# A change to a kernel

A Trainium2 kernel in raw Bass. Each change is traced through the code before it is run; then its result is given, and at the end why.

## The inputs

From the reference program:

~~~python
D_MODEL = 1024
BATCH = 1
SEQ = 512
DEPTH = 1
GRID_W = 64
D_A = D_MODEL
A_BLOCKS = 16
A_BW = D_A // A_BLOCKS
CONV_W = 4
RG_C = 8.0
N_HEADS = 16
HEAD_DIM = 64
D_B = N_HEADS * HEAD_DIM
WIN_R = 8
WIN_C = 16
IN_SPLITS = (D_A, D_A, D_B, D_B, D_B, D_B, D_MODEL, D_MODEL)
IN_COLS = sum(IN_SPLITS)
EPS = 1e-6
DEPTH_2 = 2
HEAD_DIM_2 = 128
N_MEM_TOK = 256
MEM_HEADS = 4
MEM_W = MEM_HEADS * HEAD_DIM_2
A_GROUPS = ((128, 1), (512, 4), (2048, 16))
N_A_GROUPS = len(A_GROUPS)
A_HEADS = 8
A_W = A_HEADS * HEAD_DIM_2
B_Q_HEADS = 8
B_KV_HEADS = 2
B_GROUP = B_Q_HEADS // B_KV_HEADS
B_W = B_Q_HEADS * HEAD_DIM_2
B_KV_W = B_KV_HEADS * HEAD_DIM_2
MIX_W = A_W
BRANCH_W = MIX_W + MEM_W
IN_A = 3 * N_A_GROUPS * A_W + MEM_W + BRANCH_W
IN_B = B_W + 2 * B_KV_W + MEM_W + BRANCH_W
ROPE_THETA = 500000.0
ROT_DIM_A = HEAD_DIM_2 // 4
AXIAL_THETA = 10000.0
Q_BLOCK = 128
N_A = (DEPTH_2 + 1) // 2
N_B = DEPTH_2 // 2
_drawn_inputs = setup_inputs
def setup_inputs(seed=0):
    out = dict(first_inputs(seed))
    for name, value in second_inputs(seed + 1).items():
        if name != "x":
            out[name + "_2"] = value
    return out
def setup_inputs(seed=0):
    import zlib
    import numpy as np
    out = dict(_drawn_inputs(seed))
    spreads = {}
    factors = {'g_pre': 3.185,
     'b_r_f': 8.0,
     'b_i_f': 8.0,
     'b_r_b': 8.0,
     'b_i_b': 8.0,
     'rpb': 8.0,
     'norm_g_2': 8.0,
     'mem_norm_g_2': 8.0,
     'mem_qn_g_2': 8.0,
     'mem_kn_g_2': 8.0,
     'qn_a_2': 8.0,
     'kn_a_2': 8.0,
     'qn_b_2': 8.0,
     'kn_b_2': 8.0}
    for name, (base, spread) in spreads.items():
        noise = np.random.default_rng([zlib.crc32(name.encode()), seed]).standard_normal(out[name].shape)
        drawn = base * np.exp(spread * noise) if base else spread * noise
        out[name] = __import__('jax').numpy.asarray(drawn.astype(out[name].dtype))
    for name, factor in factors.items():
        out[name] = (out[name] * factor).astype(out[name].dtype)
    return out
~~~

## The kernel

This version passes the check below. Parts that the changes do not touch are left out, as marked.

~~~python
from contextlib import ExitStack
import numpy as np
import concourse.bass as bass
from concourse import mybir
F32 = mybir.dt.float32
F32R = mybir.dt.float32r
ALU = mybir.AluOpType
ACT = mybir.ActivationFunctionType
AX_X = mybir.AxisListType.X
P = 128
SEQ = 512
D = 1024
KT = D // P
GRID_W, ROWS = 64, 8
# ... lines 15 to 17 left out
MASKED = -1e30
LOWEST = -3e38
RG_C = 8.0
RG_STEPS = 5
SETUP_ABS, SETUP_SILU = 3, 6
N_MEM = 256
HD = 128
MEM_HEADS = 4
MEM_W = MEM_HEADS * HD
A_GROUPS = 3
A_HEADS = 8
B_HEADS = 8
B_KV = 2
BRANCH = D + MEM_W
YT = BRANCH // P
HALF = YT // 2
# ... lines 34 to 44 left out
        self.n, self.base, self.per = n, dict(base), per
    def number(self, c, k, i):
        per = self.per.get(c, 0)
        return self.base[c] + k + (i * per if per else 0)
    def half(self, c, k, i):
        per = self.per.get(c, 0)
        return (self.base[c] + k) // 2 + (i * (per // 2) if per else 0)
    def parity(self, c, k):
        return (self.base[c] + k) % 2
# ... lines 54 to 57 left out
        self.eng, self.sem, self.per, self.base, self.k = eng, sem, per, 0, 0
    def begin(self, number):
        self.base, self.k = number * self.per, 0
    def at(self, number, k):
        self.base, self.k = number * self.per, k
# ... lines 63 to 65 left out
    def link(self, ins):
        self.step(ins)
        self.eng.wait_ge(self.sem, self.base + self.k)
    def end(self):
        assert self.k == self.per, (self.k, self.per)
def need(eng, sem, value):
    if not isinstance(value, int) or value > 0:
        eng.wait_ge(sem, value)
class Strip:
    def __init__(self, kind, w, col, acts, g, b, n=SEQ, par=0, sub=0, k0=0, kn=KT, qk=None, rp=None, sil=None, v=None,
                 q1=None, t=None, x=None):
        self.kind, self.w, self.col, self.acts, self.g, self.b, self.n = kind, w, col, acts, g, b, n
        self.par, self.sub, self.k0, self.kn = par, sub, k0, kn
        self.qk, self.rp, self.sil, self.v, self.q1, self.t, self.x = qk, rp, sil, v, q1, t, x
        self.first, self.last = k0 == 0, True
        self.prev = None
        self.middle = []
class Unit:
    def __init__(self, kind, lag, par, sub, u, pt0, pt1, o, first, last, yprev, ready, idx=0, mu=0, t=0):
        self.kind, self.lag, self.par, self.sub, self.u, self.pt0, self.pt1 = kind, lag, par, sub, u, pt0, pt1
        self.o, self.first, self.last, self.idx, self.mu, self.t = o, first, last, idx, mu, t
        self.yprev = yprev
        self.ready = ready
        self.groups, self.width = {"n": (4, 256), "a": (1, 768), "b": (2, 512), "m": (4, 256)}[kind]
def two_block_kernel(nc, xT, memT, vecs, w_c, w_in, gate_w, rpb, mask1, w_pa, w_pb, w_o, w_mem_kv, w_in_a,
                     w_in_b, w_out, mask_a, rope_a, rope_b, ident_d, out):
    ctx = ExitStack()
    with ctx:
        def sb(name, shape, dt=F32, scope=ctx):
            return scope.enter_context(nc.sbuf_tensor(name, shape, dt))
        def sem(name):
            return ctx.enter_context(nc.semaphore(name))
# ... lines 98 to 100 left out
        h_hi = sb("h_hi", [P, KT, SEQ], F32R)
        h_lo = sb("h_lo", [P, KT, SEQ], F32R)
        vec = sb("vec", [P, NVEC])
        silu_c = sb("silu_c", [P, KT])
        mod = sb("mod", [P, 24])
        g_scale = sb("g_scale", [P, KT])
# ... lines 107 to 111 left out
        ones = sb("ones", [P, P])
        eps = sb("eps", [P, 1])
        sq = sb("sq", [P, SEQ])
        acc = sb("acc", [P, SEQ])
# ... lines 116 to 121 left out
        eb = sb("eb", [P, SEQ])
# ... lines 123 to 130 stand in the diff
        ya_lo = sb("ya_lo", [P, KT, SEQ], F32R, b1)
# ... lines 132 to 138 left out
        k1 = [sb(f"k1_{s}", [P, SEQ + P], F32, b1a) for s in range(2)]
        v1 = [sb(f"v1_{s}", [P, 5, P], F32, b1a) for s in range(2)]
        vt1 = sb("vt1", [P, SEQ + P], F32, b1a)
        xa = sb("xa", [P, SEQ + 3], F32, b1a)
        xc = [sb(f"xc{s}", [P, SEQ], F32, b1a) for s in range(2)]
        gw = [sb(f"gw{s}", [P, 4, P], F32, b1a) for s in range(2)]
# ... lines 145 to 157 left out
        x2 = sb("x2", [P, KT, SEQ])
# ... lines 159 to 164 left out
        km = sb("km", [P, 2, MEM_HEADS, N_MEM])
        vm = sb("vm", [P, 2, N_MEM // P, MEM_W])
        rope_cos = sb("rope_cos", [P, SEQ])
        rope_sin = sb("rope_sin", [P, SEQ])
        rt = sb("rt", [P, SEQ])
        ru = sb("ru", [P, SEQ])
        vt2 = [sb(f"vt2_{s}", [P, SEQ]) for s in range(2)]
        b2a = ExitStack()
        q2 = [[sb(f"q2_{s}_{g}", [P, SEQ], F32, b2a) for g in range(A_GROUPS)] for s in range(2)]
        k2 = [sb(f"k2_{g}", [P, SEQ], F32, b2a) for g in range(A_GROUPS)]
# ... lines 175 to 186 stand in the diff
        vb2 = [sb(f"vb2_{s}", [P, 4, P], F32, b2b) for s in range(2)]
        b2b.close()
# ... lines 189 to 192 left out
        ps_s = psum("ps_s", 1024)
        ps_t = psum("ps_t", 1024)
# ... lines 195 to 208 stand in the diff
            "fsquared", "facc", "fsummed", "flogged", "frstd", "fscaled", "fnormed", "h_hi_ready", "h_lo_ready"))
        qk1_ready, vt_ready, comb_ready = sem("qk1_ready"), sem("vt_ready"), sem("comb_ready")
        scored, masked, maxed, exped, inverted, probs_ready = (sem(x) for x in (
            "scored", "masked", "maxed", "exped", "inverted", "probs_ready"))
        transposed, t_out0, t_out1, o_ready = (sem(x) for x in ("transposed", "t_out0", "t_out1", "o_ready"))
        silu_exp, silu_steps, silu_ready, gate_tanh = (sem(x) for x in (
            "silu_exp", "silu_steps", "silu_ready", "gate_tanh"))
        xa_ready, conv_steps, conv_ready = sem("xa_ready"), sem("conv_steps"), sem("conv_ready")
        rg_gates, rg_tanh, rg_steps, rg_decay, rg_root, rg_ix, h_sum = (sem(x) for x in (
            "rg_gates", "rg_tanh", "rg_steps", "rg_decay", "rg_root", "rg_ix", "h_sum"))
        y_ready, y_hi_ready, y_lo_ready = sem("y_ready"), sem("y_hi_ready"), sem("y_lo_ready")
# ... lines 220 to 227 stand in the diff
        def col_of(t, k):
            return t[:, k:k + 1] if isinstance(k, int) else t[:, bass.ds(k, 1)]
        def tile_of(t, k):
            return t[:, k, :] if isinstance(k, int) else t[:, bass.ds(k, 1), :].rearrange("p a m -> p (a m)")
        def rows(w):
# ... lines 233 to 239 stand in the diff
            return lambda i: base + i * P
        def step_block1():
            ticks = []
            for s in range(2):
                lag, g, w = s == 0, 6 * s, rows(w_in)
# ... lines 245 to 251 left out
                    (Strip("k1", w, tile2(3 * D, s), H, g + 1, g + 1, par=s, q1=2 * s + 1),
                     [("turn", units[0]), ("scores", units[1])]),
                    (Strip("v1", w, tile2(4 * D, s), H, g + 2, g + 2, par=s, v=s),
                     [("values", units[0]), ("turn", units[1]), ("gates", dict(prev, d=0))]),
                    (Strip("xa", w, tile2(0, s), H, g + 3, g + 3, par=s, t=s),
                     [("values", units[1]), ("turn_v1", dict(cur, pt0=3 * s, pt1=3 * s, v=s)),
                      ("gates", dict(prev, d=1)), ("out_b", dict(prev, y=2 * (s - 1))), ("decay", prev)]),
# ... lines 259 to 264 left out
        def step_merge():
            w = rows(w_in)
            return [(Strip("sigmoid", w, tile1(6 * D), H, 0, 0, par=0, sil=0), []),
                    (Strip("pa", rows(w_pa), tile1(0), (ya_hi, ya_lo), 1, 1, t=0, sil=0), []),
# ... lines 269 to 279 stand in the diff
                lag = s == 0
# ... lines 281 to 358 left out
                q = Strip("head", w, tile1(s * KT // B_KV * P), H, 2 * s, 2 * s, par=("qb", s), sub=("gq", 3), qk=s,
                          rp=s)
# ... lines 361 to 368 left out
        phases = {}
        before = None
        def add(name, n, per, ticks, peel_last=False):
            nonlocal counts, before
            ph = Phase(n, counts, per)
            ph.ticks, ph.before, ph.peel_last = ticks, before, peel_last
            last = None
            for strip, _ in ticks:
# ... lines 377 to 389 stand in the diff
        add("a_out", KT // 2, dict(g=4, b=2, x=2), step_out(0, "x_add"))
# ... lines 391 to 427 left out
        def run(eng, ph, do_strip, do_hook):
            def step(i, late=True, tail=False, final=False):
                def do(hooks):
                    for name, what in hooks:
                        lag = what["lag"] if isinstance(what, dict) else what.lag
                        if not (lag and not late) and not (tail and not lag):
                            do_hook(ph, name, what, i)
                for strip, hooks in ph.ticks:
                    if strip is not None and not tail:
                        do_strip(ph, strip, i, final and strip in (ph.ticks[-2][0], ph.ticks[-1][0]),
                                 lambda strip=strip: do(strip.middle))
                    elif strip is not None:
                        do(strip.middle)
                    do(hooks)
            step(0, late=False)
            looped = ph.n - 1 if ph.peel_last else ph.n
            if looped > 1:
                with eng.Fori(1, looped) as i:
                    step(i)
            if ph.peel_last:
                step(ph.n - 1, final=ph is phases["b_out"])
            step(ph.n, tail=True)
# ... lines 450 to 457 stand in the diff
                return k2[what[1]][:, :]
# ... lines 459 to 466 left out
        def y_slot(ph, what, i):
            if "head" in what:
                return what["head"][0] + what["head"][1] + i
            return what["slot"] + what["base"] if "slot" in what else \
# ... lines 471 to 486 stand in the diff
                s = ph.parity("g", st.g)
                need(sp, lo_ready, ph.number("g", st.g - 1, i))
                sp.sem_inc(load_begun, 1)
# ... lines 490 to 507 stand in the diff
            sp.dma_start(rope_sin[:, :], rope_b[1]).then_inc(rope_in, 16)
            for name in ("b_kv", "b", "b_mem", "b_out"):
                run(sp, phases[name], load_strip, hook)
            for k in range(KT):
                sp.wait_ge(x_tile, phases["b_out"].base["x"] + k + 1)
                sp.dma_start(out[k * P:(k + 1) * P, :], x2[:, k, :]).then_inc(stored, 16)
# ... lines 514 to 527 stand in the diff
            def sum_head(ph, st, i):
                pe_n = ph.number("qk", st.qk, i)
                need(pe, squared, pe_n + 1)
                pe.matmul(ps_n[:, 0:st.n], ones[:, :], sq[:, 0:st.n], start=True, stop=True).then_inc(summed, 1)
# ... lines 532 to 618 left out
            def turn_values(ph, what, i, src, tiles):
                need(pe, vt_ready, ph.number("v", what["v"] + 1, i))
                need(pe, t_out0, ph.number("pt0", what["pt0"], i))
                if tiles > 4:
                    need(pe, t_out1, ph.number("pt1", what["pt1"], i))
                for c in range(tiles):
                    tr = pe.transpose(ps_t[:, P * c:P * c + P], src[:, P * c:P * c + P], ident[:, :])
                tr.then_inc(transposed, 1)
            def hook(ph, name, what, i):
# ... lines 628 to 633 left out
                elif name == "turn_v1":
                    turn_values(ph, what, i, vt1, 5)
# ... lines 636 to 642 stand in the diff
                    need(pe, conv_ready, t + 1)
                    need(pe, rg_tanh, 2 * t + d)
                    for n in range(2):
# ... lines 646 to 668 stand in the diff
            feature_sum(4, 40, SEQ)
            for name in ("b_kv", "b", "b_mem"):
                run(pe, phases[name], strip, hook)
            pe.wait_ge(y_lo_ready, phases["b_out"].base["y"] - MEM_HEADS)
            run(pe, phases["b_out"], strip, hook)
        @block.scalar
        def _(act):
            act.preload_act_table_set("natural_log_exp_and_others")
            def split_weights(g, s, half):
                need(act, raw_in[s], 16 * (half + 1))
                need(act, strip_done, g - 1)
                act.activation(w_hi[s][:, :, :], raw[s][:, :, :], ACT.Copy).then_inc(hi_ready, 1)
# ... lines 681 to 708 stand in the diff
                    return
                if st.kind not in ("x1", "x_add", "x_last"):
                    need(act, strip_done, ph.number("g", st.g + 1, i))
                if st.kind == "q1":
                    act.activation(grid(q1[st.par][:, :])[:, :, ::-1, :], grid(src), ACT.Copy, scale=0.125).then_inc(qk1_ready, 1)
                elif st.kind == "k1":
                    act.activation(k1[st.par][:, 64:64 + SEQ], src, ACT.Copy).then_inc(qk1_ready, 1)
                    load_tile(ph, st, i)
# ... lines 717 to 723 stand in the diff
                    act.activation(xa[:, 2:2 + SEQ].rearrange("p (r c) -> p c r", r=ROWS),
                                   src.rearrange("p (c r) -> p c r", r=ROWS), ACT.Copy).then_inc(xa_ready, 1)
# ... lines 726 to 731 left out
                elif st.kind == "sigmoid":
                    need(act, (merge_a, merge_b)[st.par], ph.number("t", 0, i))
                    act.activation(sz[st.par][:, :], src, ACT.Tanh, scale=0.5).then_inc(gate_tanh, 1)
                elif st.kind == "head":
                    need(act, normed, ph.number("qk", st.qk, i))
                    act.activation(sq[:, 0:st.n], src, ACT.Square).then_inc(squared, 1)
                elif st.kind == "x1":
# ... lines 739 to 745 stand in the diff
                    square(SQ["a_out"] - ph.base["x"] + x, tile_of(x2, x - ph.base["x"]), SEQ)
            def load_tile(ph, st, i):
                t, par = ph.number("t", st.par, i), st.par
                need(act, comb_ready, 2 * ph.number("t", st.par - 1, i))
                for r in range(ROWS):
                    src = bass.AP(tensor=rpb.tensor, offset=t * (15 * 2 * 47) + (ROWS - 1 - r) * 2 * 47,
# ... lines 752 to 791 left out
            def hook(ph, name, what, i):
                if name == "scores":
                    exps(ph, what, i)
                elif name == "turn":
                    need(act, transposed, ph.number("pt0", what.pt0 + 1, i))
                    act.activation(pt_sb[:, 0:512], ps_t[:, 0:512], ACT.Copy).then_inc(t_out0, 1)
                elif name in ("turn_v1", "turn_v2", "turn_vm"):
                    need(act, transposed, ph.number("pt0", what["pt0"] + 1, i))
                    if name == "turn_v1":
                        dst, n = v1[what["par"]][:, 0:4, :], 512
# ... lines 802 to 810 stand in the diff
                    need(act, rg_gates, n + 1)
# ... lines 812 to 825 left out
                elif name == "root":
                    t = ph.number("t", what["t"], i)
                    need(act, rg_steps, RG_STEPS * t + 2)
                    act.activation(t_rg[:, :, :], t_rg[:, :, :], ACT.Sqrt, scale=0.25).then_inc(rg_root, 1)
# ... lines 830 to 832 left out
                elif name == "out_a":
# ... lines 834 to 839 stand in the diff
            run(act, phases["block1"], strip, hook)
# ... lines 841 to 846 left out
            act.wait_ge(strip_done, phases["x1"].base["g"])
# ... lines 848 to 867 stand in the diff
            for name in ("b_kv", "b", "b_mem", "b_out"):
                run(act, phases[name], strip, hook)
        @block.gpsimd
        def _(pool):
            pool.memset(ones[:, :], 1.0)
            pool.memset(eps[:, :], EPS).then_inc(pool_setup, 1)
            def split_weights(g, s):
                need(pool, hi_ready, g + 1)
                pool.tensor_tensor(w_lo[s][:, :, :], raw[s][:, :, :], w_hi[s][:, :, :].bitcast(F32),
                                   ALU.subtract).then_inc(lo_ready, 1)
            def split_h(first, dst, hi, width):
                for k in range(KT):
# ... lines 880 to 898 stand in the diff
# ... lines 899 to 915 left out
            def hook(ph, name, what, i):
# ... lines 917 to 926 left out
                elif name == "out_b":
                    at = ph.number("t", what["t"], i)
                    split_y(ph, what["y"], i, tile_of(yb_lo, at), tile_of(yb_hi, at))
                elif name == "out_a":
                    at = ph.number("t", what["t"], i)
                    split_y(ph, what["y"], i, tile_of(ya_lo, at), tile_of(ya_hi, at))
# ... lines 933 to 938 stand in the diff
                if st.kind == "pb":
# ... lines 940 to 950 stand in the diff
            split_h(32, h_lo, h_hi, SEQ)
            pool.wait_ge(rope_in, 64)
# ... lines 953 to 955 left out
        def _(dve):
            made = [0]
            def link(ins):
                made[0] += 1
                ins.then_inc(setup, 1)
                dve.wait_ge(setup, made[0])
# ... lines 962 to 992 left out
# ... lines 993 to 1018 stand in the diff
            def evacuate(ph, st, i):
                src = ps_out[ph.parity("b", st.b)][:, 0:st.n]
# ... lines 1021 to 1045 left out
                elif st.kind == "x1":
# ... lines 1047 to 1053 left out
                    for a in range(4):
                        ins = dve.tensor_tensor(
                            tile_of(x2, x).rearrange("p (a r c) -> p a r c", a=4, r=ROWS)[:, a],
# ... lines 1057 to 1063 stand in the diff
                    t = tile_of(x2, x - ph.base["x"])
                    dve.tensor_tensor(t, src, t, ALU.add).then_inc(x_tile, 1)
                    if st.kind == "x_add":
                        accumulate(SQ["a_out"] - ph.base["x"] + x, SEQ)
            def scale_head(ph, st, i):
                src, dst = ps_out[ph.parity("b", st.b)][:, 0:st.n], head_dst(ph, st, i)
# ... lines 1070 to 1118 left out
            def hook(ph, name, what, i):
# ... lines 1120 to 1124 left out
                    dve.tensor_copy(pt_sb[:, 512:n], ps_t[:, 512:n]).then_inc(t_out1, 1)
# ... lines 1126 to 1131 stand in the diff
                    need(dve, rg_ix, ph.number("t", what["t"] - 1, i))
# ... lines 1133 to 1178 left out
                elif name in ("out_b", "out_y"):
# ... lines 1180 to 1187 left out
                    if name == "out_b":
                        for q in range(4):
                            tile = [grid(a[:, :])[:, q] for a in (y_tmp, ps_o, gate)]
                            ins = dve.scalar_tensor_tensor(tile[0], tile[1][:, ::-1, :], 0.5, tile[2], ALU.mult,
                                                           ALU.mult)
# ... lines 1193 to 1224 stand in the diff
            normalise_mem(0)
# ... lines 1226 to 1237 stand in the diff
            for name in ("b_kv", "b", "b_mem", "b_out"):
# ... lines 1239 to 1251 left out
    mask_a = np.where(ok, 0.0, MASKED).astype(np.float32)
# ... lines 1253 to 1263 left out
    return dict(mask1=np.ascontiguousarray(mask1), mask_a=mask_a, rope_a=np.stack([cos_a, sin_a]),
                rope_b=np.stack([cos_b, sin_b]), ident_d=np.eye(P, dtype=np.float32))
# ... lines 1266 to 1279 left out
    qk = w_in_a[:, :6 * D].reshape(D, 6 * A_HEADS, HD)[:, :, perm].reshape(D, 6 * D)
# ... lines 1281 to 1283 left out
        xT=x.reshape(ROWS, GRID_W, D).transpose(2, 1, 0).reshape(D, SEQ), memT=a["mem_2"][0].T,
        vecs=np.concatenate([by_tile(parts[n]) for n in VEC], axis=1), w_c=a["w_c"][0], w_in=a["w_in"][0],
        gate_w=np.stack([a["w_r_f"][0], a["w_i_f"][0], a["w_r_b"][0], a["w_i_b"][0]], axis=2),
        rpb=np.pad(bias, ((0, 0), (0, 0), (0, 0), (8, 8))), w_pa=a["w_pa"][0], w_pb=a["w_pb"][0], w_o=a["w_o"][0],
        w_mem_kv=a["w_mem_kv_2"], w_in_a=np.concatenate([qk, w_in_a[:, 6 * D:]], axis=1),
# ... lines 1289 to 1300 left out
~~~

## The check

Each version is built for the chip and then run in the instruction-level simulator with its race detector on. The run must end, and the outputs must be finite and agree with the reference within bounds. A version can fail by a data race, a semaphore race, a deadlock, NaN or inf, wrong values, a read of memory that it has not written, or a refusal by the build. The simulator fills memory that was never written with NaN and refuses most reads of bytes that still belong to an earlier tile. The race detector takes semaphore waits and drains, with what follows from them, as order. Queue order serves between TensorE's matmuls and transposes, except in the row-tile case below; on another engine it does not order a compute instruction's write after an earlier compute instruction's read, whatever the distance. It also counts as data races, when nothing orders them, two engines on one PSUM bank and 32-partition quadrant, reads included; two matmuls from different row tiles of one tiling mode into one bank and quadrant; and two Pool instructions in which different Q7 cores both read or both write the same 16 partitions, the cores being counted from each operand's start partition. A wait on an engine's compute instruction covers its earlier compute instructions. Most reads of SBUF or PSUM bytes last written under another tensor's name are refused, padding included.

## Change 1, to the kernel above

~~~diff
--- before.py
+++ after.py
@@ -123,8 +123,16 @@
         y_tmp = sb("y_tmp", [P, SEQ])
         sz = [sb(f"sz{n}", [P, SEQ]) for n in range(2)]
         start = ExitStack()
-        wc_sb = [sb(f"wc{n}", [P, KT, D], F32, start) for n in range(3)]
+        k_mem = sb("k_mem", [P, 2, MEM_HEADS, N_MEM], F32, start)
+        v_mem = sb("v_mem", [P, 2, N_MEM // P, MEM_W], F32, start)
+        mem_x = sb("mem_x", [P, KT, N_MEM], F32, start)
+        mem_hi = sb("mem_hi", [P, KT, N_MEM], F32R, start)
+        mem_lo = sb("mem_lo", [P, KT, N_MEM], F32R, start)
+        mem_rstd = sb("mem_rstd", [P, N_MEM], F32, start)
         x0 = sb("x0", [P, KT, SEQ], F32, start)
+        x_rstd = sb("x_rstd", [P, SEQ], F32, start)
+        wc_rows = [sb(f"wc_rows{s}", [P, 3 * D], F32, start) for s in range(2)]
+        mod_acc = sb("mod_acc", [P, 3 * D], F32, start)
         start.close()
         b1 = ExitStack()
         ya_hi = sb("ya_hi", [P, KT, SEQ], F32R, b1)
@@ -175,12 +183,6 @@
         v2 = [sb(f"v2_{g}", [P, 4, P], F32, b2a) for g in range(A_GROUPS)]
         msk_a = sb("msk_a", [P, 4 * SEQ + 2 * P], F32, b2a)
         b2a.close()
-        b2m = ExitStack()
-        mem_x = sb("mem_x", [P, KT, N_MEM], F32, b2m)
-        mem_hi = sb("mem_hi", [P, KT, N_MEM], F32R, b2m)
-        mem_lo = sb("mem_lo", [P, KT, N_MEM], F32R, b2m)
-        mem_rstd = sb("mem_rstd", [P, N_MEM], F32, b2m)
-        b2m.close()
         b2b = ExitStack()
         qb2 = [sb(f"qb2_{s}", [P, SEQ], F32, b2b) for s in range(2)]
         kb2 = [sb(f"kb2_{s}", [P, SEQ], F32, b2b) for s in range(2)]
@@ -195,14 +197,14 @@
         ps_o = psum("ps_o", 512)
         const_in, x_in, mask1_in, memx_in, mask_a_in, rope_in = (sem(x) for x in (
             "const_in", "x_in", "mask1_in", "memx_in", "mask_a_in", "rope_in"))
-        wc_in = [sem(f"wc_in{n}") for n in range(3)]
+        wc_in = [sem(f"wc_in{n}") for n in range(2)]
         raw_in = [sem(f"raw_in{s}") for s in range(2)]
         brow_in = [sem(f"brow_in{s}") for s in range(2)]
         gw_in = [sem(f"gw_in{s}") for s in range(2)]
         xr_in = [sem(f"xr_in{s}") for s in range(2)]
         hi_ready, lo_ready, strip_done = sem("hi_ready"), sem("lo_ready"), sem("strip_done")
-        pool_setup, setup, setup_act, mod_done, mod_ready = (sem(x) for x in (
-            "pool_setup", "setup", "setup_act", "mod_done", "mod_ready"))
+        pool_setup, setup, setup_act, mod_steps, mod_done, kv_out, kv_in = (sem(x) for x in (
+            "pool_setup", "setup", "setup_act", "mod_steps", "mod_done", "kv_out", "kv_in"))
         squared, summed, logged, rstd_ready, normed, crossed, turned, head_ready = (sem(x) for x in (
             "squared", "summed", "logged", "rstd_ready", "normed", "crossed", "turned", "head_ready"))
         fsquared, facc, fsummed, flogged, frstd, fscaled, fnormed, h_hi_ready, h_lo_ready = (sem(x) for x in (
@@ -220,8 +222,9 @@
         merge_a, merge_b, x_scaled, x_tile, stored = (sem(x) for x in (
             "merge_a", "merge_b", "x_scaled", "x_tile", "stored"))
         load_begun, softmax_begun = sem("load_begun"), sem("softmax_begun")
-        b1_zeroed, acc_zero, x_normed, mem_rstd_kept = (sem(x) for x in (
-            "b1_zeroed", "acc_zero", "x_normed", "mem_rstd_kept"))
+        b1_zeroed, acc_zero, x_normed = (sem(x) for x in ("b1_zeroed", "acc_zero", "x_normed"))
+        k_kept, v_kept = (nc.dram_tensor(name, (P, 2 * MEM_HEADS * N_MEM), F32, kind="Internal").ap()
+                          for name in ("k_kept", "v_kept"))
         def vcol(name, k, n=1):
             at = VEC[name][0] + k
             return vec[:, at:at + n] if isinstance(at, int) else vec[:, bass.ds(at, n)]
@@ -233,7 +236,7 @@
             return w.rearrange("(k p) n -> p k n", p=P)
         H = (h_hi, h_lo)
         counts = dict.fromkeys(("g", "b", "qk", "rp", "sil", "sgm", "u", "mu", "pt0", "pt1", "v", "y", "t", "q1",
-                                "x"), 0)
+                                "x", "m"), 0)
         def tile2(base, s):
             return lambda i: base + (i * 2 + s) * P
         def tile1(base):
@@ -269,11 +272,14 @@
                     (Strip("sigmoid", w, tile1(7 * D), H, 2, 2, par=1, sil=1), []),
                     (Strip("pb", rows(w_pb), tile1(0), (yb_hi, yb_lo), 3, 3, t=0, sil=1), [])]
         def step_mem(layer):
-            w = rows(w_mem_kv[layer])
-            return [(Strip("head", w, tile1(0), (mem_hi, mem_lo), 0, 0, n=N_MEM, par=("km", layer), qk=0,
-                           sub=("mem_kn", layer)), []),
-                    (Strip("value", w, tile1(MEM_W), (mem_hi, mem_lo), 1, 1, n=N_MEM, v=0),
-                     [("turn_vm", dict(lag=False, pt0=0, v=0, layer=layer))])]
+            ticks, w = [], rows(w_mem_kv[layer])
+            for s in range(2):
+                ticks += [(Strip("head", w, tile2(0, s), (mem_hi, mem_lo), 2 * s, 2 * s, n=N_MEM, par=("km", layer, s),
+                                 qk=s, sub=("mem_kn", layer)), []),
+                          (Strip("value", w, tile2(MEM_W, s), (mem_hi, mem_lo), 2 * s + 1, 2 * s + 1, n=N_MEM, v=s),
+                           [("turn_vm", dict(lag=False, pt0=s, v=s, layer=layer, s=s)),
+                            ("mod", dict(lag=False, s=s))])]
+            return ticks
         def step_a():
             ticks, w = [], rows(w_in_a)
             for s in range(2):
@@ -377,13 +383,14 @@
                 if strip is not None:
                     strip.prev, last = last, strip
             counts, before, phases[name] = ph.after(), ph, ph
+        for layer in range(2):
+            add(f"mem{layer}", MEM_HEADS // 2, dict(g=4, b=4, qk=2, pt0=2, v=2, m=2), step_mem(layer),
+                peel_last=layer > 0)
         add("block1", KT // 2, dict(g=12, b=12, sil=4, u=4, mu=4, pt0=6, pt1=6, v=2, y=4, t=2, q1=4), step_block1())
         counts["t"] = 0
         add("merge", KT, dict(g=4, b=4, sgm=2, y=1, t=1), step_merge())
         add("x1", KT // 2, dict(g=2, b=2, x=2), [(Strip("x1", rows(w_o), tile2(0, s), (m_hi, m_lo), s, s, par=s, x=s),
                                                   []) for s in range(2)], peel_last=True)
-        for layer in range(2):
-            add(f"mem{layer}", MEM_HEADS, dict(g=2, b=2, qk=1, pt0=1, v=1), step_mem(layer))
         add("a", A_HEADS // 2, dict(g=20, b=20, qk=12, rp=12, sil=2, u=8, mu=8, pt0=14, pt1=8, v=6, y=2), step_a())
         mem_per = dict(g=8, b=8, qk=4, sil=4, u=4, pt0=4, pt1=4, y=4)
         add("a_mem", 1, mem_per, step_mem_heads(0, w_in_a, 3 * A_GROUPS * D, 3 * A_GROUPS * D + MEM_W + D))
@@ -450,8 +457,7 @@
         def head_dst(ph, st, i):
             what = st.par
             if what[0] == "km":
-                return km[:, what[1], i, :] if isinstance(i, int) else \
-                    km[:, what[1], bass.ds(i, 1), :].rearrange("p a n -> p (a n)")
+                return tile_of(k_mem[:, what[1]], 2 * i + what[2])
             if what[0] == "qa":
                 return q2[what[1]][what[2]][:, :]
             if what[0] == "ka":
@@ -471,16 +477,14 @@
                 ph.number("y", what["y"], i) - ph.base["y"] + what["base"]
         def grid(t):
             return t.rearrange("p (t c r) -> p t c r", t=4, r=ROWS)
-        SQ = dict(pre=0, x1=8, a=16, mem=24, a_out=32)
+        SQ = dict(mem=0, pre=8, x1=16, a=24, a_out=32)
         TMP = [p_sb[:, 0:SEQ], p_sb[:, SEQ:2 * SEQ]]
         block = ctx.enter_context(nc.Block())
         @block.sync
         def _(sp):
             sp.dma_start(vec[:, :], vecs).then_inc(const_in, 16)
             sp.dma_start(ident[:, :], ident_d).then_inc(const_in, 16)
-            sp.dma_start(x0[:, :, :], rows(xT)).then_inc(x_in, 16)
-            for n in range(3):
-                sp.dma_start(wc_sb[n][:, :, :], rows(w_c)[:, :, n * D:(n + 1) * D]).then_inc(wc_in[n], 16)
+            sp.dma_start(mem_x[:, :, :], rows(memT)).then_inc(memx_in, 16)
             def load_strip(ph, st, i, final, middle):
                 col = st.col(i)
                 cols = slice(col, col + P) if isinstance(col, int) else bass.ds(sp.snap(col), P)
@@ -490,18 +494,7 @@
                 sp.dma_start(raw[s][:, 0:st.kn, :], st.w[:, st.k0:st.k0 + st.kn, cols]).then_inc(raw_in[s], 16)
             def hook(ph, name, what, i):
                 pass
-            run(sp, phases["block1"], load_strip, hook)
-            run(sp, phases["merge"], load_strip, hook)
-            run(sp, phases["x1"], load_strip, hook)
-            sp.wait_ge(strip_done, phases["mem0"].base["g"])
-            sp.dma_start(mem_x[:, :, :], rows(memT)).then_inc(memx_in, 16)
-            sp.dma_start(rope_cos[:, :], rope_a[0]).then_inc(rope_in, 16)
-            sp.dma_start(rope_sin[:, :], rope_a[1]).then_inc(rope_in, 16)
-            run(sp, phases["mem0"], load_strip, hook)
-            run(sp, phases["mem1"], load_strip, hook)
-            sp.wait_ge(strip_done, phases["a"].base["g"])
-            sp.dma_start(msk_a[:, :], mask_a).then_inc(mask_a_in, 16)
-            for name in ("a", "a_mem", "a_out"):
+            for name in ("mem0", "mem1", "block1", "merge", "x1", "a", "a_mem", "a_out"):
                 run(sp, phases[name], load_strip, hook)
             sp.wait_ge(head_ready, phases["b_kv"].base["rp"])
             sp.dma_start(rope_cos[:, :], rope_b[0]).then_inc(rope_in, 16)
@@ -514,14 +507,6 @@
             sp.wait_ge(stored, 16 * KT)
         @block.tensor
         def _(pe):
-            pe.wait_ge(setup, SETUP_SILU)
-            for j in range(24):
-                if j % 8 == 0:
-                    pe.wait_ge(wc_in[j // 8], 16)
-                for k in range(KT):
-                    mm = pe.matmul(ps_s[:, j:j + 1], wc_sb[j // 8][:, k, (j % 8) * P:(j % 8 + 1) * P],
-                                   silu_c[:, k:k + 1], start=(k == 0), stop=(k == KT - 1))
-            mm.then_inc(mod_done, 1)
             def feature_sum(n_sum, squares, n):
                 pe.wait_ge(facc, squares)
                 pe.matmul(ps_n[:, 0:n], ones[:, :], acc[:, 0:n], start=True, stop=True).then_inc(fsummed, 1)
@@ -636,7 +621,7 @@
                 elif name == "turn_v2":
                     turn_values(ph, what, i, vt2[ph.parity("v", what["v"])], 4)
                 elif name == "turn_vm":
-                    turn_values(ph, what, i, vt2[0], 2)
+                    turn_values(ph, what, i, vt2[ph.parity("v", what["v"])], 2)
                 elif name == "gates":
                     t, d, par = ph.number("t", what["t"], i), what["d"], what["par"]
                     need(pe, gw_in[par], 32 * ph.half("t", what["t"] + 2, i))
@@ -646,23 +631,28 @@
                         mm = pe.matmul(ps_s[:, SEQ * n:SEQ * n + SEQ], gw[par][:, 2 * d + n, :], xc[par][:, :],
                                        start=True, stop=True)
                     mm.then_inc(rg_gates, 1)
+            first_split = {phases[name]: first for name, first in (("mem0", 0), ("mem1", 8), ("block1", 16), ("a", 24),
+                                                                   ("b_kv", 32))}
+            pe.wait_ge(const_in, 32)
             pe.wait_ge(pool_setup, 1)
-            feature_sum(0, 8, SEQ)
-            pe.wait_ge(const_in, 32)
-            first_split = {phases[name]: first for name, first in (("block1", 0), ("a", 8), ("mem0", 16), ("mem1", 24),
-                                                                   ("b_kv", 32))}
+            feature_sum(0, 8, N_MEM)
+            run(pe, phases["mem0"], strip, hook)
+            feature_sum(1, 16, SEQ)
+            run(pe, phases["mem1"], strip, hook)
+            pe.wait_ge(mod_steps, KT)
+            for j in range(24):
+                mm = pe.matmul(ps_s[:, j:j + 1], mod_acc[:, P * j:P * j + P], ones[:, 0:1], start=True, stop=True)
+            mm.then_inc(mod_done, 1)
             pe.wait_ge(b1_zeroed, 1)
             run(pe, phases["block1"], strip, hook)
             pe.wait_ge(y_lo_ready, phases["merge"].base["y"])
             run(pe, phases["merge"], strip, hook)
             pe.wait_ge(y_lo_ready, phases["x1"].base["y"])
             run(pe, phases["x1"], strip, hook)
-            feature_sum(1, 16, SEQ)
             feature_sum(2, 24, SEQ)
-            feature_sum(3, 32, N_MEM)
-            run(pe, phases["mem0"], strip, hook)
-            run(pe, phases["mem1"], strip, hook)
+            feature_sum(3, 32, SEQ)
             run(pe, phases["a"], strip, hook)
+            pe.wait_ge(kv_in, 32)
             run(pe, phases["a_mem"], strip, hook)
             pe.wait_ge(y_lo_ready, phases["a_out"].base["y"] - MEM_HEADS)
             run(pe, phases["a_out"], strip, hook)
@@ -681,28 +671,24 @@
             def square(n, src, width):
                 need(act, facc, n)
                 act.activation(sq[:, 0:width], src, ACT.Square).then_inc(fsquared, 1)
-            def feature_rstd(n, width):
+            def feature_rstd(n, width, dst=sq):
                 act.wait_ge(fsummed, n + 1)
                 act.activation(sq[:, 0:width], ps_n[:, 0:width], ACT.Ln, bias=eps[:, :],
                                scale=1.0 / D).then_inc(flogged, 1)
                 act.wait_ge(flogged, n + 1)
-                act.activation(sq[:, 0:width], sq[:, 0:width], ACT.Exp, scale=-0.5).then_inc(frstd, 1)
+                act.activation(dst[:, 0:width], sq[:, 0:width], ACT.Exp, scale=-0.5).then_inc(frstd, 1)
             def split_h(first, dst, width):
                 for k in range(KT):
                     act.wait_ge(fnormed, first + k + 1)
                     act.activation(dst[:, k, :], TMP[k % 2][:, 0:width], ACT.Copy).then_inc(h_hi_ready, 1)
+            act.dma_start(x0[:, :, :], rows(xT)).then_inc(x_in, 16)
+            for s in range(2):
+                act.dma_start(wc_rows[s][:, :], w_c[s * P:s * P + P, :]).then_inc(wc_in[s], 16)
             act.wait_ge(const_in, 32)
             act.wait_ge(pool_setup, 1)
             act.activation(setup_e[:, 0:8], vcol("c", 0, 8), ACT.Exp, scale=-1.0).then_inc(setup_act, 1)
             act.wait_ge(setup, SETUP_ABS)
             act.activation(lam_t[:, 1, :], lam_t[:, 1, :], ACT.Exp, scale=-1.0).then_inc(setup_act, 1)
-            act.wait_ge(x_in, 16)
-            for k in range(KT):
-                square(k, x0[:, k, :], SEQ)
-            feature_rstd(0, SEQ)
-            split_h(0, h_hi, SEQ)
-            split_weights(0, 0, 0)
-            split_weights(1, 1, 0)
             def evacuate(ph, st, i):
                 src = ps_out[ph.parity("b", st.b)][:, 0:st.n]
                 if st.kind in ("pa", "pb"):
@@ -717,7 +703,7 @@
                 elif st.kind == "v1":
                     act.activation(vt1[:, 64:64 + SEQ], src, ACT.Copy).then_inc(vt_ready, 1)
                 elif st.kind == "value":
-                    dst = vt2[0 if st.n < SEQ else ph.parity("v", st.v)]
+                    dst = vt2[ph.parity("v", st.v)]
                     act.activation(dst[:, 0:st.n], src, ACT.Copy).then_inc(vt_ready, 1)
                 elif st.kind == "xa":
                     need(act, conv_ready, ph.number("t", st.t, i))
@@ -739,7 +725,7 @@
                     x = ph.number("x", st.x, i)
                     need(act, x_tile, x + 1)
                     load_x(x, st.par, i)
-                    square(8 + x, tile_of(x2, x), SEQ)
+                    square(SQ["x1"] + x, tile_of(x2, x), SEQ)
                 elif st.kind == "x_add" and st.last:
                     x = ph.number("x", st.x, i)
                     need(act, x_tile, x + 1)
@@ -802,9 +788,18 @@
                     elif name == "turn_v2":
                         dst, n = what["dst"][:, :, :], 512
                     else:
-                        c = slice(P * i, P * i + P) if isinstance(i, int) else bass.ds(i * P, P)
-                        dst, n = vm[:, what["layer"], :, c], 256
+                        at = (2 * i + what["s"]) * P
+                        c = slice(at, at + P) if isinstance(at, int) else bass.ds(at, P)
+                        dst, n = v_mem[:, what["layer"], :, c], 256
                     act.activation(dst, ps_t[:, 0:n].rearrange("p (c d) -> p c d", d=P), ACT.Copy).then_inc(t_out0, 1)
+                elif name == "mod":
+                    at, par = ph.number("m", what["s"], i), what["s"]
+                    if isinstance(at, int) and at + 2 >= KT:
+                        return
+                    need(act, mod_steps, at + 1)
+                    at = (at + 2) * P
+                    src = w_c[at:at + P, :] if isinstance(at, int) else w_c[bass.ds(at, P), :]
+                    act.dma_start(wc_rows[par][:, :], src).then_inc(wc_in[par], 16)
                 elif name == "gates":
                     t, d = ph.number("t", what["t"], i), what["d"]
                     n = 2 * t + d
@@ -834,6 +829,26 @@
                     split_y(ph, what["y"], i, tile_of(ya_hi, ph.number("t", what["t"], i)))
                 elif name == "out_y":
                     split_y(ph, what["y"], i, tile_of(y_hi, y_slot(ph, what, i)))
+            act.wait_ge(memx_in, 16)
+            for k in range(KT):
+                square(SQ["mem"] + k, mem_x[:, k, :], N_MEM)
+            feature_rstd(0, N_MEM, mem_rstd)
+            split_weights(0, 0, 0)
+            split_weights(1, 1, 0)
+            split_h(0, mem_hi, N_MEM)
+            run(act, phases["mem0"], strip, hook)
+            split_h(8, mem_hi, N_MEM)
+            act.wait_ge(x_in, 16)
+            for k in range(KT):
+                square(SQ["pre"] + k, x0[:, k, :], SEQ)
+            feature_rstd(1, SEQ, x_rstd)
+            run(act, phases["mem1"], strip, hook)
+            act.wait_ge(normed, phases["block1"].base["qk"])
+            act.wait_ge(t_out0, phases["block1"].base["pt0"])
+            act.dma_start(k_kept, k_mem[:, :, :, :].rearrange("p l h n -> p (l h n)")).then_inc(kv_out, 16)
+            act.dma_start(v_kept, v_mem[:, :, :, :].rearrange("p l c n -> p (l c n)")).then_inc(kv_out, 16)
+            split_h(16, h_hi, SEQ)
+            act.wait_ge(kv_out, 32)
             act.preload_act_table_set("exp_and_others")
             act.wait_ge(b1_zeroed, 1)
             act.dma_start(msk1[:, :, :], mask1).then_inc(mask1_in, 16)
@@ -848,20 +863,19 @@
             for k in range(2):
                 act.dma_start(xr[k][:, :], xT[k * P:(k + 1) * P, :]).then_inc(xr_in[k], 16)
             run(act, phases["x1"], strip, hook)
-            feature_rstd(1, SEQ)
+            act.wait_ge(strip_done, phases["a"].base["g"])
+            act.dma_start(rope_cos[:, :], rope_a[0]).then_inc(rope_in, 16)
+            act.dma_start(rope_sin[:, :], rope_a[1]).then_inc(rope_in, 16)
+            act.dma_start(msk_a[:, :], mask_a).then_inc(mask_a_in, 16)
+            act.dma_start(km[:, :, :, :].rearrange("p l h n -> p (l h n)"), k_kept).then_inc(kv_in, 16)
+            act.dma_start(vm[:, :, :, :].rearrange("p l c n -> p (l c n)"), v_kept).then_inc(kv_in, 16)
+            feature_rstd(2, SEQ)
             act.wait_ge(x_normed, KT)
             for k in range(KT):
-                square(16 + k, x2[:, k, :], SEQ)
-            feature_rstd(2, SEQ)
-            split_h(8, h_hi, SEQ)
-            act.wait_ge(memx_in, 16)
-            for k in range(KT):
-                square(24 + k, mem_x[:, k, :], N_MEM)
-            feature_rstd(3, N_MEM)
-            split_h(16, mem_hi, N_MEM)
-            run(act, phases["mem0"], strip, hook)
-            split_h(24, mem_hi, N_MEM)
-            for name in ("mem1", "a", "a_mem", "a_out"):
+                square(SQ["a"] + k, x2[:, k, :], SEQ)
+            feature_rstd(3, SEQ)
+            split_h(24, h_hi, SEQ)
+            for name in ("a", "a_mem", "a_out"):
                 run(act, phases[name], strip, hook)
             feature_rstd(4, SEQ)
             split_h(32, h_hi, SEQ)
@@ -880,19 +894,6 @@
                     pool.wait_ge(h_hi_ready, first + k + 1)
                     pool.tensor_tensor(dst[:, k, :], TMP[k % 2][:, 0:width], hi[:, k, :].bitcast(F32),
                                        ALU.subtract).then_inc(h_lo_ready, 1)
-            split_h(0, h_lo, h_hi, SEQ)
-            pool.wait_ge(mod_done, 1)
-            pool.wait_ge(fnormed, 8)
-            for s in range(2):
-                pool.memset(k1[s][:, 0:64], 0.0)
-                pool.memset(k1[s][:, 64 + SEQ:], 0.0)
-                pool.memset(gw[s][:, :, :], 0.0)
-            pool.memset(vt1[:, 0:64], 0.0)
-            pool.memset(vt1[:, 64 + SEQ:], 0.0)
-            pool.memset(xa[:, 0:2], 0.0)
-            pool.memset(xa[:, 2 + SEQ:], 0.0).then_inc(b1_zeroed, 1)
-            split_weights(0, 0)
-            split_weights(1, 1)
             def strip(ph, st, i, final, middle):
                 if st.prev is not None and st.prev.rp is not None:
                     rotate(ph, st.prev, i)
@@ -933,6 +934,22 @@
                 elif name == "out_y":
                     at = y_slot(ph, what, i)
                     split_y(ph, what["y"], i, tile_of(y_lo, at), tile_of(y_hi, at))
+            split_weights(0, 0)
+            split_weights(1, 1)
+            split_h(0, mem_lo, mem_hi, N_MEM)
+            run(pool, phases["mem0"], strip, hook)
+            split_h(8, mem_lo, mem_hi, N_MEM)
+            run(pool, phases["mem1"], strip, hook)
+            pool.wait_ge(mod_done, 1)
+            split_h(16, h_lo, h_hi, SEQ)
+            for s in range(2):
+                pool.memset(k1[s][:, 0:64], 0.0)
+                pool.memset(k1[s][:, 64 + SEQ:], 0.0)
+                pool.memset(gw[s][:, :, :], 0.0)
+            pool.memset(vt1[:, 0:64], 0.0)
+            pool.memset(vt1[:, 64 + SEQ:], 0.0)
+            pool.memset(xa[:, 0:2], 0.0)
+            pool.memset(xa[:, 2 + SEQ:], 0.0).then_inc(b1_zeroed, 1)
             run(pool, phases["block1"], strip, hook)
             def merge_strip(ph, st, i, final, middle):
                 strip(ph, st, i, final, middle)
@@ -940,11 +957,7 @@
                     split_y(ph, 0, i, tile_of(m_lo, i), tile_of(m_hi, i))
             run(pool, phases["merge"], merge_strip, hook)
             run(pool, phases["x1"], strip, hook)
-            split_h(8, h_lo, h_hi, SEQ)
-            split_h(16, mem_lo, mem_hi, N_MEM)
-            run(pool, phases["mem0"], strip, hook)
-            split_h(24, mem_lo, mem_hi, N_MEM)
-            run(pool, phases["mem1"], strip, hook)
+            split_h(24, h_lo, h_hi, SEQ)
             pool.wait_ge(rope_in, 32)
             for name in ("a", "a_mem", "a_out"):
                 run(pool, phases[name], strip, hook)
@@ -993,26 +1006,26 @@
             def accumulate(n, width):
                 need(dve, fsquared, n + 1)
                 dve.tensor_tensor(acc[:, 0:width], acc[:, 0:width], sq[:, 0:width], ALU.add).then_inc(facc, 1)
-            for k in range(KT):
-                accumulate(k, SEQ)
-                dve.wait_ge(facc, k + 1)
-            dve.wait_ge(mod_done, 1)
-            link(dve.tensor_tensor(mod[:, :], ps_s[:, 0:24], vcol("b_c", 0, 24), ALU.add))
-            link(dve.tensor_scalar(g_scale[:, :], mod[:, 8:16], 1.0, None, ALU.add))
-            link(dve.tensor_tensor(g_scale[:, :], g_scale[:, :], vcol("g_pre", 0, 8), ALU.mult))
-            def normalise(n_rstd, first, src, gain, width, shift=None):
+            def sum_squares(n, width):
+                for k in range(KT):
+                    accumulate(n + k, width)
+                    dve.wait_ge(facc, n + k + 1)
+            def zero_acc(n, fsum):
+                dve.wait_ge(fsummed, fsum)
+                dve.memset(acc[:, :], 0.0).then_inc(acc_zero, 1)
+                dve.wait_ge(acc_zero, n)
+            def normalise(n_rstd, first, src, gain, width, shift=None, rstd=sq):
                 dve.wait_ge(frstd, n_rstd)
                 for k in range(KT):
                     need(dve, h_lo_ready, first + k - 1)
                     t = TMP[k % 2][:, 0:width]
-                    ins = dve.scalar_tensor_tensor(t, src[:, k, :], gain[:, k:k + 1], sq[:, 0:width], ALU.mult,
+                    ins = dve.scalar_tensor_tensor(t, src[:, k, :], gain[:, k:k + 1], rstd[:, 0:width], ALU.mult,
                                                    ALU.mult)
                     if shift is not None:
                         ins.then_inc(fscaled, 1)
                         dve.wait_ge(fscaled, k + 1)
                         ins = dve.tensor_scalar(t, t, shift[:, k:k + 1], None, ALU.add)
                     ins.then_inc(fnormed, 1)
-            normalise(1, 0, x0, g_scale, SEQ, shift=mod)
             silu_chain = Chain(dve, silu_steps, 2)
             rg_chain = Chain(dve, rg_steps, RG_STEPS)
             conv_chain = Chain(dve, conv_steps, 3)
@@ -1057,7 +1070,7 @@
                             xt[:, :].rearrange(grid, a=4, r=ROWS)[:, a],
                             xr[st.par][:, :].rearrange(grid, a=4, r=ROWS)[:, a], ALU.add)
                     ins.then_inc(x_tile, 1)
-                    accumulate(8 + x, SEQ)
+                    accumulate(SQ["x1"] + x, SEQ)
                 elif st.kind in ("x_add", "x_last") and st.last:
                     x = ph.number("x", st.x, i)
                     need(dve, strip_done, ph.number("g", st.g + 1, i))
@@ -1126,6 +1139,16 @@
                 elif name == "turn_v1":
                     need(dve, transposed, ph.number("pt0", what["pt0"] + 1, i))
                     dve.tensor_copy(v1[what["par"]][:, 4, :], ps_t[:, 512:640]).then_inc(t_out1, 1)
+                elif name == "mod":
+                    at, rows_in = ph.number("m", what["s"], i), wc_rows[what["s"]]
+                    need(dve, wc_in[what["s"]], 16 * (ph.half("m", what["s"], i) + 1))
+                    if isinstance(at, int) and at == 0:
+                        ins = dve.tensor_scalar(mod_acc[:, :], rows_in[:, :], silu_c[:, 0:1], None, ALU.mult)
+                    else:
+                        need(dve, mod_steps, at)
+                        ins = dve.scalar_tensor_tensor(mod_acc[:, :], rows_in[:, :], col_of(silu_c[:, :], at),
+                                                       mod_acc[:, :], ALU.mult, ALU.add)
+                    ins.then_inc(mod_steps, 1)
                 elif name == "conv":
                     t, par = ph.number("t", what["t"], i), what["par"]
                     need(dve, xa_ready, t + 1)
@@ -1193,32 +1216,12 @@
                         ins.then_inc(y_ready, 1)
                     else:
                         dve.tensor_tensor(y_tmp[:, :], ps_o[:, :], gate[:, :], ALU.mult).then_inc(y_ready, 1)
-            run(dve, phases["block1"], strip, hook)
-            run(dve, phases["merge"], strip, hook)
-            dve.memset(acc[:, :], 0.0).then_inc(acc_zero, 1)
-            dve.wait_ge(acc_zero, 1)
-            run(dve, phases["x1"], strip, hook)
-            dve.wait_ge(frstd, 2)
-            dve.memset(acc[:, :], 0.0).then_inc(acc_zero, 1)
-            dve.wait_ge(acc_zero, 2)
-            for k in range(KT):
-                dve.scalar_tensor_tensor(x2[:, k, :], x2[:, k, :], vcol("g_final", k), sq[:, :], ALU.mult,
-                                         ALU.mult).then_inc(x_normed, 1)
-            for k in range(KT):
-                accumulate(16 + k, SEQ)
-                dve.wait_ge(facc, 16 + k + 1)
-            normalise(3, 8, x2, vcol("norm_g", 0, 8), SEQ)
-            dve.memset(acc[:, :], 0.0).then_inc(acc_zero, 1)
-            dve.wait_ge(acc_zero, 3)
-            for k in range(KT):
-                accumulate(24 + k, N_MEM)
-                dve.wait_ge(facc, 24 + k + 1)
-            dve.wait_ge(frstd, 4)
-            dve.tensor_copy(mem_rstd[:, :], sq[:, 0:N_MEM]).then_inc(mem_rstd_kept, 1)
-            dve.wait_ge(mem_rstd_kept, 1)
+            sum_squares(SQ["mem"], N_MEM)
+            zero_acc(1, 1)
             def normalise_mem(layer):
+                dve.wait_ge(frstd, 1)
                 for k in range(KT):
-                    need(dve, h_lo_ready, 16 + 8 * layer + k - 1)
+                    need(dve, h_lo_ready, 8 * layer + k - 1)
                     dve.scalar_tensor_tensor(TMP[k % 2][:, 0:N_MEM], mem_x[:, k, :],
                                              vcol("mem_norm_g", 8 * layer + k), mem_rstd[:, :], ALU.mult,
                                              ALU.mult).then_inc(fnormed, 1)
@@ -1226,12 +1229,28 @@
             run(dve, phases["mem0"], strip, hook)
             dve.wait_ge(strip_done, phases["mem1"].base["g"])
             normalise_mem(1)
+            sum_squares(SQ["pre"], SEQ)
             run(dve, phases["mem1"], strip, hook)
+            zero_acc(2, 2)
+            dve.wait_ge(mod_done, 1)
+            link(dve.tensor_tensor(mod[:, :], ps_s[:, 0:24], vcol("b_c", 0, 24), ALU.add))
+            link(dve.tensor_scalar(g_scale[:, :], mod[:, 8:16], 1.0, None, ALU.add))
+            link(dve.tensor_tensor(g_scale[:, :], g_scale[:, :], vcol("g_pre", 0, 8), ALU.mult))
+            normalise(2, 16, x0, g_scale, SEQ, shift=mod, rstd=x_rstd)
+            run(dve, phases["block1"], strip, hook)
+            run(dve, phases["merge"], strip, hook)
+            run(dve, phases["x1"], strip, hook)
+            dve.wait_ge(frstd, 3)
+            zero_acc(3, 3)
+            for k in range(KT):
+                dve.scalar_tensor_tensor(x2[:, k, :], x2[:, k, :], vcol("g_final", k), sq[:, :], ALU.mult,
+                                         ALU.mult).then_inc(x_normed, 1)
+            sum_squares(SQ["a"], SEQ)
+            normalise(4, 24, x2, vcol("norm_g", 0, 8), SEQ)
             dve.wait_ge(rope_in, 32)
             for name in ("a", "a_mem"):
                 run(dve, phases[name], strip, hook)
-            dve.memset(acc[:, :], 0.0).then_inc(acc_zero, 1)
-            dve.wait_ge(acc_zero, 4)
+            zero_acc(4, 4)
             run(dve, phases["a_out"], strip, hook)
             normalise(5, 32, x2, vcol("norm_g", 8, 8), SEQ)
             dve.wait_ge(rope_in, 64)
~~~

### Trace

1. The hunks in order.
   - Buffers: `wc_sb` (3 x 32768 B per partition) leaves `start`. `k_mem`, `v_mem`, `mem_x`, `mem_hi`, `mem_lo`, `mem_rstd`, `x_rstd`, `wc_rows`, `mod_acc` enter it, and `b2m` goes.
   - Semaphores: `wc_in` has two, `mod_steps`, `kv_out`, `kv_in` are added, `mem_rstd_kept` goes; DRAM gets `k_kept`, `v_kept`.
   - Counts and phases: count `m`; `step_mem` has four strips per trip and a `mod` hook; mem0 and mem1 become the first phases.
   - `head_dst`: `k_mem` replaces `km`; `SQ` is renumbered.
   - SP: loads `mem_x` first and loses the phase-specific loads.
   - PE: 24 matmuls of `mod_acc` by `ones[:, 0:1]` into `ps_s`; `turn_vm` uses `vt2` by parity.
   - ACT: loads `x0`, `wc_rows`; value evacuation into `vt2[parity]`; K/V spilled and reloaded.
   - Pool: the border memsets move behind `mod_done`.
   - DVE: `mod` accumulation, `sum_squares`, `zero_acc`, `normalise` with `rstd`.

2. Space of `start`, after. `k_mem` 2*4*256*4 = 8192, offset 0. `v_mem` 8192, at 8192. `mem_x` 8192 at 16384, `mem_hi` at 24576, `mem_lo` at 32768. `mem_rstd` 1024 at 40960. `x0` 16384 at 41984. `x_rstd` 2048 at 58368. `wc_rows` 2*12288 at 60416. `mod_acc` 12288 at 84992, ending at 97280. Before it was 98304 + 16384 = 114688. The scope shrinks, so space closes.

3. The `mod` arithmetic. mem0: base 0, n = 2. i = 0, s = 0: `at` = 0, DVE waits `wc_in[0]` >= 16 and multiplies by `silu_c[:, 0:1]`, `mod_steps` = 1. s = 1: `at` = 1, waits `mod_steps` >= 1. i = 1: `at` = 2, `ph.half` = 1, so `wc_in[0]` >= 32. mem1: base 4, `at` = 4..7, half 2 then 3, so 48 and 64. ACT reloads rows `at + 2` after `mod_steps` >= `at + 1`, the reader of that slot; at `at` = 6, 7 `at + 2 >= KT` returns, with mem1 peeled so its last trip has an integer `i`. Eight row blocks are covered once. PE waits `mod_steps` >= 8, and the sum over partitions by `ones` gives `ps_s[:, j]`. The values close.

4. Does the K/V spill lose data? ACT waits `normed` and `t_out0` to the bases of block1, then issues both DMAs on `kv_out`, waits 32 before block1, and PE waits `kv_in` >= 32 before `a_mem`. The Trainium skill states that only the full increment shows that a DMA landed; both DMAs together need 32, and 32 is the full count. This closes.

5. `acc` and `sq`. `sum_squares(SQ["mem"])` brings `facc` to 8, PE reads `acc` and raises `fsummed`; `zero_acc(1, 1)` waits for `fsummed` >= 1 before its memset. `feature_rstd(0, N_MEM, mem_rstd)` waits `flogged` before reading `sq`. `normalise_mem` waits `frstd` >= 1. Closed.

6. Do the Pool memsets of `k1`, `gw`, `vt1`, `xa` land on live `start` bytes? Pool waits `mod_done`, which follows all reads of `wc_rows` and `mod_acc`, and `split_h(16, ...)` follows the normalised tiles, which read `x0`. `k_mem` and `v_mem` fill 0..16384, the 16384 bytes of `ya_hi` if it heads `b1`; ACT writes that after `kv_out`. Closed as far as the printed lines go.

7. Which buffers do mem0 and mem1 use that are outside `start`? `evacuate` on ACT for kind `value` writes `dst = vt2[ph.parity("v", st.v)]`, and PE reads it in `turn_values(ph, what, i, vt2[...], 2)`. `vt2` is allocated after `start.close()`, after `x2`, `km`, `vm`, `rope_cos`, `rope_sin`, `rt`, `ru`. Formerly these phases ran after x1, when `start` was dead. Now `x0`, `wc_rows` and `mod_acc` are live. Question: does `vt2` share bytes with them?

8. Lower bound. Let B be the bytes allocated before `start`. After the close, `x2` 16384, `km` 8192, `vm` 8192 and four buffers of 2048 precede `vt2`, so `vt2` starts no lower than B + 40960, the start of `mem_rstd`. Lines 159 to 164 can only push it up.

9. Upper bound. Above `vt2` (4096) phase a holds nine q2/k2 tiles (18432), `v2` (6144) and `msk_a` (2304*4 = 9216), 33792 in all. The Trainium skill gives about 208 KiB usable, 212992. So `vt2` starts at or below 212992 - 37888 = 175104. B contains `h_hi`, `h_lo` 32768; `raw`, `w_hi`, `w_lo` two slots each of 4096, 24576; `sq`, `acc`, `eb`, `y_tmp` 8192; `sz` 4096; `ones`, `ident` 1024; `p_sb` and `pt_sb`, 1024 columns each by the unit widths, 8192. That is 78848 without `vec`, `gate` and the rest. The declarations of `raw`, `w_hi`, `w_lo`, `ident`, `p_sb` and `pt_sb` are left out, but the use of `raw`, `w_hi`, `w_lo`, `ident` and `p_sb` in mem and block1 alike requires them to be permanent, and `pt_sb`, used from block1 on, is likely allocated with them. `start` thus ends at 78848 + 97280 = 176128 or higher, above 175104. So `vt2` begins inside the span from `mem_rstd` to the end of `mod_acc`.

10. Exact victim: the left-out lines decide it. If they hold `y_hi` and `y_lo` of YT = 12 tiles (49152 B together), `vt2` starts at 90112, inside `mod_acc` (84992..97280). With half of that it starts at 65536, inside `wc_rows`. With neither, it touches `mem_rstd` and `x0`.

11. Is any of the three ordered? `mod_acc`: ACT writes `vt2[0]` after `strip_done`; DVE's first `mod` waits only `wc_in[0]` and writes all of `mod_acc`; the printed DVE code has no wait on `vt_ready` or on PE's transposes (`transposed`) there, though a left-out hook line could add one. The reverse, ACT writing `vt2[1]` at the next value strip, has no wait on `mod_steps` before it: ACT's own `mod` hook does wait `mod_steps` >= 1, but that covers only DVE's first step, and DVE's second step then meets PE's reading of `vt2[1]`. `wc_rows`: its DMA is issued early by ACT, and ACT never waits `wc_in`, so the first `vt2` write meets the DMA's write. `x0`: ACT waits `x_in` only after mem0. The first two cases are unordered.

12. Is it instead a refused read? PE would read `vt2` bytes last written as `mod_acc`, or DVE would read `x0` or `wc_rows` bytes written as `vt2`. That fault also exists, but in the first two cases the unordered write comes no later than the read it spoils, so the race is met first there.

13. Remaining places. `vt2` parity: ACT and PE both use `ph.parity("v", ...)`, consistent. `rt` and `ru` are not used by these heads, which have no `rp`. DVE reads `mod` from `ps_s` after `mod_done`; PE's next write to `ps_s` in block1 sits behind `b1_zeroed`, which follows `fnormed`, hence DVE's reads. These close.

14. Weighing: arithmetic, semaphore counts and the spill hold. The fault is `vt2`, used in the first phases while its bytes belong to the live `start` scope. The expected result is a data race between ACT's evacuation or PE's read of `vt2` and a DMA or DVE write of the `start` buffer beneath, with a refused read as the second possibility.

Verdict before the run: it fails with a data race (chance of passing: 13 in 100).

### Result

The version failed with a data race.

~~~text
RaceCondition: Single-core race (core 0)
WRITE(vt2_0) without proper synchronization with prior op WRITE(mod_acc) which is DVE instruction #49, but this WRITE is only synchronized with DVE instructions through #47.
Prior Instruction I-9512 : DVE TensorScalarPtr wait:S[wc_in0]>=16 out=[dt.float32@mod_acc_set:[[3072, 128], [1, 3072]]] in=[dt.float32@wc_rows0_set:[[3072, 128], [1, 3072]], dt.float32@silu_c_set:[[8, 128], [1, 1]]] op0=AluOpType.mult reverse0=False op1=AluOpType.bypass reverse1=False apply_transpose=False is_tensor_scalar_addr=False is_scalar_tensor_tensor=False is_tensor_tensor_scan=False negate_second_output=False  update:S[mod_steps]++1
Current Instruction I-6222 : ACT Activation wait:S[strip_done]>=2 out=[dt.float32@vt2_0_set:[[512, 128], [1, 256]]] in=[dt.float32@ps_out1_set:[[512, 128], [1, 256]], 0, 1, 0] func=ActivationFunctionType.Copy  update:S[vt_ready]++1
~~~

## Trying a fix

Steps 7 and 11 found it: ACT's first value evacuation writes `vt2_0` after `strip_done` >= 2, synchronized with DVE only through #47, over `mod_acc`, written by DVE #49. Memory values need two staging buffers inside `start`, disjoint from its live tensors; this leaves later scopes' sizes alone.

~~~diff
--- before.py
+++ after.py
@@ -134,4 +134,5 @@
         wc_rows = [sb(f"wc_rows{s}", [P, 3 * D], F32, start) for s in range(2)]
         mod_acc = sb("mod_acc", [P, 3 * D], F32, start)
+        vt_mem = [sb(f"vt_mem{s}", [P, N_MEM], F32, start) for s in range(2)]
         start.close()
         b1 = ExitStack()
@@ -622,5 +623,5 @@
                     turn_values(ph, what, i, vt2[ph.parity("v", what["v"])], 4)
                 elif name == "turn_vm":
-                    turn_values(ph, what, i, vt2[ph.parity("v", what["v"])], 2)
+                    turn_values(ph, what, i, vt_mem[ph.parity("v", what["v"])], 2)
                 elif name == "gates":
                     t, d, par = ph.number("t", what["t"], i), what["d"], what["par"]
@@ -704,5 +705,5 @@
                     act.activation(vt1[:, 64:64 + SEQ], src, ACT.Copy).then_inc(vt_ready, 1)
                 elif st.kind == "value":
-                    dst = vt2[ph.parity("v", st.v)]
+                    dst = (vt_mem if st.n < SEQ else vt2)[ph.parity("v", st.v)]
                     act.activation(dst[:, 0:st.n], src, ACT.Copy).then_inc(vt_ready, 1)
                 elif st.kind == "xa":
~~~

Both users of the memory values move together, and `vt2` is first written in phase a. `start` grows by 2048 to 99328 bytes, below its former 114688. A buffer is rewritten only after ACT's `turn_vm` hook has waited for `transposed`, and block1 reuses the bytes behind `mod_done`. No count changes. The main risk is a second fault hidden so far, for example another tensor of a left-out line that overlaps `start`, or the K/V reload. Chance of passing: 66 in 100.

The patched version failed with a data race.

~~~text
RaceCondition: Single-core race (core 0)
WRITE(sq) without proper synchronization with prior op READ(sq) which is Activation instruction #75, but this WRITE is only synchronized with Activation instructions through #74.
Prior Instruction I-6330 : ACT Activation wait:S[flogged]>=2 out=[dt.float32@x_rstd_set:[[512, 128], [1, 512]]] in=[dt.float32@sq_set:[[512, 128], [1, 512]], 0, -0.5, 0] func=ActivationFunctionType.Exp  update:S[frstd]++1
Current Instruction I-6333 : ACT Activation wait:S[normed]>=4 out=[dt.float32@sq_set:[[512, 128], [1, 256]]] in=[dt.float32@ps_out0_set:[[512, 128], [1, 256]], 0, 1, 0] func=ActivationFunctionType.Square  update:S[squared]++1
~~~

### A second try, on top of the first

The run shows that the first fault is gone and that it hid another. ACT #75, the Exp of `feature_rstd(1, SEQ, x_rstd)`, reads `sq` after `flogged` >= 2 and raises `frstd`. `run(act, phases["mem1"], ...)` follows at once, and its first head writes `sq` by Square after `normed` >= 4. That wait concerns mem0's heads and says nothing of #75, so this write is synchronized with ACT only through #74. The change's call without a following `split_h` sets it off: nothing between the Exp and the Square waits for `frstd`, and queue order does not order a write after a read on ACT. After `feature_rstd(0, N_MEM, mem_rstd)` the waits of `split_h` on `fnormed` cover the Exp. A wait for `frstd` inside `feature_rstd` covers both calls and keeps the rule in one place.

~~~diff
--- before.py
+++ after.py
@@ -679,4 +679,5 @@
                 act.wait_ge(flogged, n + 1)
                 act.activation(dst[:, 0:width], sq[:, 0:width], ACT.Exp, scale=-0.5).then_inc(frstd, 1)
+                act.wait_ge(frstd, n + 1)
             def split_h(first, dst, width):
                 for k in range(KT):
~~~

The five calls use n = 0 to 4 in order and each Exp raises `frstd` once, so `n + 1` is always reached by ACT alone and no deadlock follows. The head Square then comes after the Exp's read of `sq`. DVE's waits on `frstd` stay valid, and no space changes. What remains is a third fault further on, in the spill, the `msk_a` load or the reuse of `start` by block1, where left-out declarations decide. Chance of passing: 70 in 100.

The patched version passed the check.

The second run no longer reports the `vt2_0` and `mod_acc` pair, and the last run passes; the patched version was not run on a chip. The added wait cures the second fault at call 1. The other calls were already ordered by later waits, so a wait placed right after `feature_rstd(1, SEQ, x_rstd)` would be the narrower place. The K/V spill and reload are kept.

## Why change 1 failed

Two rules decide the case, both from the check. Two engines' writes to the same bytes must be ordered by semaphore waits or drains, or by what follows from them, and on ACT queue order does not order a write after an earlier read.

Before the change, mem0 and mem1 ran after x1, when `start` was dead, and waits on DVE's results followed every `feature_rstd` before `sq` was written again.

A chip would be harmed by the first fault (not run). The Trainium skill's architecture page calls unsynchronised access to the same memory by two engines a real hazard. If ACT's write comes second, it destroys part of `mod_acc`; if DVE's comes second but before PE has read, it destroys the value tile. In any order, the next trip's write of `vt2_0` lands on the running sum, since ACT's `mod` hook has by then waited for `mod_steps` >= 2. The runs do not show that a chip would meet the second fault.

The trace in hindsight. The deciding work is steps 7 to 9, which place `vt2` inside the live part of `start`. Step 11 names the pair that the first run reports.

Step 11 is false where it says that ACT's write of `vt2[1]` "has no wait on `mod_steps` before it". The `mod` hook of s = 0 makes ACT wait `mod_steps` >= 1 first, as its own next clause admits.

Step 5's "Closed" overlooks the second fault, which the run of the first try reports. It checks `sq` at `feature_rstd(0, N_MEM, mem_rstd)` and never looks at the call before mem1.

Step 1 overstates that SP loses the phase-specific loads: SP still loads `rope_b` before b_kv. It is also false that Pool's border memsets "move behind `mod_done`": before the change they already followed `pool.wait_ge(mod_done, 1)`.

Step 9 inferred left-out declarations, and step 10 guessed tile sizes. The first message settles that `vt2_0` meets `mod_acc`. Step 12's refused read does not appear in the patched version.

To carry over. When phases are moved earlier into a closed allocation scope's lifetime, list every buffer they touch that was allocated after the close, and compute its address range against the tiles still live there. Then check, for each scratch buffer, that the waits which ordered its next write still stand between the two in the new order.
